# A change to a kernel

A Trainium2 kernel in Tile for eight cores. Each change is traced through the code before it is run; then its result is given, and at the end why.

## The inputs

From the reference program:

~~~python
D_MODEL = 1024
BATCH = 1
SEQ = 512
DEPTH = 2
D_MIX = D_MODEL
D_S5 = D_MIX // 2
S5_GROUP = 16
S5_GROUPS = D_S5 // S5_GROUP
S5_STATE = 64
DT_MIN = 0.001
DT_MAX = 0.1
D_GLA = D_MIX - D_S5
GLA_HEADS = 4
GLA_DV = D_GLA // GLA_HEADS
GLA_DK = GLA_DV // 2
GLA_KDIM = GLA_HEADS * GLA_DK
GLA_GATE_RANK = 16
GLA_GATE_NORM = 16.0
GLA_CHUNK = 64
D_IN = D_S5 + 2 * GLA_KDIM + 2 * D_GLA + GLA_GATE_RANK
D_FF = 256 * (-(-(8 * D_MODEL) // (3 * 256)))
EPS = 1e-6
kernel_name = "hymba_s5_gla_hybrid_trunk"
_drawn_inputs = setup_float32
def setup_float32(seed: int = 0) -> dict:
    key = jax.random.key(0)
    ks = jax.random.split(key, 22)
    n_idx = jnp.arange(S5_STATE, dtype=jnp.float32)
    lam_im = jnp.broadcast_to(jnp.pi * n_idx, (DEPTH, S5_GROUPS, S5_STATE))
    return {
        'x': _normal(ks[0], (BATCH, SEQ, D_MODEL), 1.0),
        'norm_mix': 1.0 + _normal(ks[1], (DEPTH, D_MODEL), 0.02),
        'w_in': _normal(ks[2], (DEPTH, D_MODEL, D_IN), D_MODEL ** -0.5),
        's5_lam_re': -0.5 + _normal(ks[3], (DEPTH, S5_GROUPS, S5_STATE), 0.01),
        's5_lam_im': lam_im + _normal(ks[4], (DEPTH, S5_GROUPS, S5_STATE), 0.01),
        's5_b_re': _normal(ks[5], (DEPTH, S5_GROUPS, S5_STATE, S5_GROUP), (2 * S5_GROUP) ** -0.5),
        's5_b_im': _normal(ks[6], (DEPTH, S5_GROUPS, S5_STATE, S5_GROUP), (2 * S5_GROUP) ** -0.5),
        's5_c_re': _normal(ks[7], (DEPTH, S5_GROUPS, S5_GROUP, S5_STATE), S5_STATE ** -0.5),
        's5_c_im': _normal(ks[8], (DEPTH, S5_GROUPS, S5_GROUP, S5_STATE), S5_STATE ** -0.5),
        's5_d': _normal(ks[9], (DEPTH, D_S5), 1.0),
        's5_log_step': jax.random.uniform(ks[10], (DEPTH, S5_GROUPS), jnp.float32,
                                          minval=math.log(DT_MIN), maxval=math.log(DT_MAX)),
        's5_w_glu': _normal(ks[11], (DEPTH, D_S5, D_S5), D_S5 ** -0.5),
        's5_b_glu': _normal(ks[12], (DEPTH, D_S5), 0.02),
        's5_out_norm': 1.0 + _normal(ks[13], (DEPTH, D_S5), 0.02),
        'gla_w_gate': _normal(ks[14], (DEPTH, GLA_GATE_RANK, GLA_KDIM), GLA_GATE_RANK ** -0.5),
        'gla_b_gate': _normal(ks[15], (DEPTH, GLA_KDIM), 0.1),
        'gla_out_norm': 1.0 + _normal(ks[16], (DEPTH, D_GLA), 0.02),
        'w_out': _normal(ks[17], (DEPTH, D_MIX, D_MODEL), D_MIX ** -0.5),
        'norm_ffn': 1.0 + _normal(ks[18], (DEPTH, D_MODEL), 0.02),
        'w_ffn_in': _normal(ks[19], (DEPTH, D_MODEL, 2 * D_FF), D_MODEL ** -0.5),
        'w_ffn_out': _normal(ks[20], (DEPTH, D_FF, D_MODEL), D_FF ** -0.5),
        'norm_final': 1.0 + _normal(ks[21], (D_MODEL,), 0.02),
    }
def setup_float32(seed=0):
    import zlib
    import numpy as np
    out = dict(_drawn_inputs(seed))
    spreads = {}
    factors = {'s5_lam_re': 8.0,
     's5_b_glu': 7.353,
     's5_out_norm': 3.119,
     'gla_out_norm': 5.718,
     'norm_ffn': 3.112,
     'norm_final': 2.749}
    for name, (base, spread) in spreads.items():
        noise = np.random.default_rng([zlib.crc32(name.encode()), seed]).standard_normal(out[name].shape)
        drawn = base * np.exp(spread * noise) if base else spread * noise
        out[name] = __import__('jax').numpy.asarray(drawn.astype(out[name].dtype))
    for name, factor in factors.items():
        out[name] = (out[name] * factor).astype(out[name].dtype)
    return out
def setup_inputs():
    return {k: jnp.asarray(v).astype(jnp.bfloat16) for k, v in setup_float32(0).items()}
~~~

## The kernel

This version passes the check below. Parts that the changes do not touch are left out, as marked.

~~~python
import heapq
import math
from concourse import mybir
import concourse.bass as bass
from concourse.masks import make_identity
A = mybir.ActivationFunctionType
O = mybir.AluOpType
BF = mybir.dt.bfloat16
F32 = mybir.dt.float32
GROUPS = [list(range(8))]
NL = 2
NH = 2
TB = 512 // NH
TR = TB // 8
L = 8
NC = TB // L
NP = TB // 128
FFT = [(0, 128), (128, 128), (256, 96)]
EPS = 1e-6
START = {"PE": 10.4, "DVE": 10.45, "ACT": 11.1, "POOL": 9.7}
HT_A, HT_B, S5_0 = 11.5, 13.6, 10.6
ACTSET = "natural_log_exp_and_others"
def input_shard_spec():
    ax = ("core_a", "core_b", "hbm")
    return {
        "s5_lam_re": (None, ax, None),
        "s5_lam_im": (None, ax, None),
# ... lines 28 to 37 left out
class Ev:
    def __init__(self):
        self.t, self.waiters = None, []
class Join:
    def __init__(self, *gens):
        self.gens = gens
class Node:
    def __init__(self, gen, parent, bias):
        self.gen, self.parent, self.bias, self.left, self.t = gen, parent, bias, 0, 0.0
NOWAIT = "nowait"
LAT = 0.15
class Order:
    def __init__(self):
        self.free = {}
        self.ready = self.end = 0.0
        self.evs = []
        self.heap, self.n = [], 0
    def note(self, eng, cost, lat=LAT):
        st = max(self.ready, self.free.get(eng, 0.0))
        self.free[eng] = st + cost
        self.last = st + cost
        self.end = max(self.end, st + cost + lat)
    def push(self, node, t):
        node.t = t
        self.n += 1
        heapq.heappush(self.heap, (t + node.bias, self.n, node))
    def set(self, ev):
        self.evs.append(ev)
    def run(self, *gens):
        for bias, g in gens:
            self.push(Node(g, None, bias), 0.0)
        while self.heap:
            _, _, node = heapq.heappop(self.heap)
            self.ready = self.end = self.last = node.t
            try:
                y = next(node.gen)
                done = False
            except StopIteration:
                y, done = None, True
            for ev in self.evs:
                ev.t = self.end
                for wnode in ev.waiters:
                    self.push(wnode, max(wnode.t, ev.t))
            self.evs = []
            if done:
                p = node.parent
                if p is not None:
                    p.left -= 1
                    p.t = max(p.t, self.end)
                    if p.left == 0:
                        self.push(p, p.t)
            elif isinstance(y, Join):
                node.left, node.t = len(y.gens), self.end
                for g in y.gens:
                    self.push(Node(g, node, node.bias), self.end)
            elif isinstance(y, Ev):
                if y.t is None:
                    node.t = self.end
                    y.waiters.append(node)
                else:
                    self.push(node, max(self.end, y.t))
            elif y is NOWAIT:
                self.push(node, self.last)
            else:
                self.push(node, self.end + (y or 0.0))
class Eng:
    def __init__(self, eng, name, order):
        self.eng, self.name, self.order, self.inst = eng, name, order, None
    def cost(self, fn, out, a, k):
        n = 1
        for d in out.shape[1:]:
            n *= d
        if self.name == "PE":
            return max(0.027, n * 0.6e-3), 0.22
        if self.name == "ACT":
            return 0.07 + n * 0.84e-3 + (0.09 if "bias" in k else 0.0), LAT
        if self.name == "POOL":
            return 0.26 + n * 1.25e-3, LAT
        aps = [out] + [x for x in a[1:] if hasattr(x, "dtype")]
        wide = any(x.dtype == F32 for x in aps)
        f = 2.0 if "scan" in fn else 1.0 if wide or "scalar_tensor" in fn else 0.5
        return (0.13 if "scalar_tensor" in fn else 0.068) + n * 1.04e-3 * f, LAT
    def __getattr__(self, name):
        fn = getattr(self.eng, name)
        def call(*a, **k):
            self.inst = fn(*a, **k)
            out = a[0] if a else k["out"]
            c, lat = self.cost(name, out, a, k)
            self.order.note(self.name, c, lat)
            return self.inst
        return call
class K:
    def __init__(self, tc, ins, out):
        self.tc, self.nc, self.ins, self.out = tc, tc.nc, ins, out
        nc = self.nc
        self.o = Order()
        self.v = Eng(nc.vector, "DVE", self.o)
        self.pe = Eng(nc.tensor, "PE", self.o)
        self.ac = Eng(nc.scalar, "ACT", self.o)
        self.po = Eng(nc.gpsimd, "POOL", self.o)
        self.slots, self.slotw = {}, {}
    def psum(self, shape, dt, kind, h):
        tag = f"{kind}_{h}"
        big = kind == "big"
        self.slots.setdefault(tag, 2 if big else 1)
        while not self.slots[tag]:
            ev = Ev()
            self.slotw.setdefault(tag, []).append(ev)
            yield ev
        self.slots[tag] -= 1
        return (self.pb if big else self.ps).tile(shape, dt, name=tag, tag=tag)
    def free(self, kind, h):
        tag = f"{kind}_{h}"
        self.slots[tag] += 1
        if self.slotw.get(tag):
            self.o.set(self.slotw[tag].pop(0))
    def act(self, out, in_, func, **kw):
        return self.ac.activation(out, in_, func, **kw)
    def f(self, shape, name):
        return self.w.tile(shape, F32, name=name)[:]
    def after(self, inst, anchor):
        self.tc.add_manual_dep(inst.ins, anchor.ins.name,
                               mybir.DependencyInfo(mybir.DependencyClass.Sync, mybir.DependencyReason.DATA), reason="pace")
    def small(self, eng, name, shape, src, dt=BF):
        t = self.w.tile(shape, dt, name=name)
        eng.dma_start(out=t[:], in_=src)
        return t
    def loads_first(self):
        nc, ins, w = self.nc, self.ins, self.w
# ... lines 167 to 170 left out
        self.xrow = [w.tile([TR, 1024], BF, name=f"xrow{h}") for h in range(NH)]
        for h in range(NH):
            sp.dma_start(out=self.xrow[h][:], in_=ins["x"][0, bass.ds(pid * TR + h * TB, TR), :])
        self.win = [w.tile([128, 8, 336], BF, name=f"win{l}") for l in range(NL)]
        self.wglu = [w.tile([128, 4, 512], BF, name=f"wglu{l}") for l in range(NL)]
        self.wffo = [w.tile([128, 3, 1024], BF, name=f"wffo{l}") for l in range(NL)]
# ... lines 177 to 181 left out
    def loads_pool(self):
        ins, po = self.ins, self.nc.gpsimd
        self.bpar = [self.small(po, f"b{n}", [128, NL * 2, 16], ins[f"s5_b_{n}"].rearrange("l (j g) p h -> (g p) (l j) h", j=2)) for n in ("re", "im")]
        self.cnat = [self.small(po, f"c{n}nat", [128, 64], ins[f"s5_c_{n}"].rearrange("l g h p -> (l g h) p")) for n in ("re", "im")]
    def loads_second(self):
        ins, w, sp = self.ins, self.w, self.nc.sync
        small = self.small
        for _ in self.load_win(0):
            pass
        self.grow = w.tile([24, 128], BF, name="grow")
        sp.dma_start(out=self.grow[0:16], in_=ins["norm_ffn"].rearrange("l (k p) -> (l k) p", p=128))
        sp.dma_start(out=self.grow[16:24], in_=ins["norm_final"].rearrange("(k p) -> k p", p=128))
        self.wgate = w.tile([80, NL, 64], BF, name="wgate")
# ... lines 195 to 197 left out
        self.bglu = w.tile([1, NL, 512], BF, name="bglu")
# ... lines 199 to 201 left out
    def load_win(self, l):
# ... lines 203 to 212 left out
        ):
            s = src[:, :, 2048:2064] if off is None else src[:, :, bass.ds(off, n)]
            yield self.nc.sync.dma_start(out=self.win[l][:, :, dst:dst + n], in_=s)
    def load_glu(self, l):
        yield self.nc.sync.dma_start(out=self.wglu[l][:], in_=self.ins["s5_w_glu"][l].rearrange("(p g) n -> p g n", g=4))
    def load_out(self, l):
        self.wout.append(self.w.tile([128, 8, 1024], BF, name="wout"))
        for z in (1, 0):
            src = self.ins["w_out"][l, z * 512:(z + 1) * 512].rearrange("(p g) n -> p g n", g=4)
            for q in range(2):
                yield self.nc.sync.dma_start(out=self.wout[l][:, 4 * z + 2 * q:4 * z + 2 * q + 2, :], in_=src[:, 2 * q:2 * q + 2])
    def load_ffi(self, l):
        self.wffi.append(self.w.tile([128, 8, 704], BF, name="wffi"))
        src = self.ins["w_ffn_in"][l].rearrange("(k p) n -> p k n", p=128)
        for q in range(2):
            for z in range(2):
                yield self.nc.sync.dma_start(out=self.wffi[l][:, 4 * q:4 * q + 4, z * 352:(z + 1) * 352],
                                             in_=src[:, 4 * q:4 * q + 4, bass.ds(self.pid * 352 + z * 2816, 352)])
    def load_ffo(self, l):
        for kt, (m0, mn) in enumerate(FFT):
            yield self.nc.sync.dma_start(out=self.wffo[l][0:mn, kt, :], in_=self.ins["w_ffn_out"][l, m0:m0 + mn, :])
    def paced(self, loads, cost, gap):
        for i in loads:
            if self.v.inst is not None:
                self.after(i, self.v.inst)
            o = self.o
            o.ready += 2.0
            o.note("DMA", cost, 0.0)
            o.end = max(o.last - 2.0, o.ready - 2.0)
            yield gap
    def loader(self):
        yield self.evHT[1]
        yield from self.paced(self.load_glu(0), 1.6, 0.0)
        yield from self.paced(self.load_out(0), 1.6, 0.0)
        yield from self.paced(self.load_ffi(0), 1.1, 0.4)
        yield from self.paced(self.load_ffo(0), 0.7, 0.4)
        yield from self.paced(self.load_win(1), 0.75, 1.0)
        yield from self.paced(self.load_glu(1), 1.6, 2.0)
        yield from self.paced(self.load_ffo(1), 0.7, 1.5)
        yield self.evrows
        yield from self.paced(self.load_out(1), 1.6, 2.0)
        yield self.evffn
        yield from self.paced(self.load_ffi(1), 1.1, 1.5)
    def consts(self):
# ... lines 257 to 259 left out
        self.ident = w.tile([128, 128], BF, name="ident")
        make_identity(nc, self.ident[:])
        NK = L + 1 + NC + 1
        self.kvec = w.tile([128, NK], F32, name="kvec")
        g.iota(self.kvec[:, 0:L + 1], pattern=[[1, L + 1]], base=0, channel_multiplier=0, allow_small_or_imprecise_dtypes=True)
        g.iota(self.kvec[:, L + 1:NK], pattern=[[L, NC + 1]], base=0, channel_multiplier=0, allow_small_or_imprecise_dtypes=True)
        self.loads_pool()
        self.ones = w.tile([128, 128], BF, name="ones")
        v.memset(self.ones[:], 1.0)
        self.epsc = w.tile([128, 1], F32, name="epsc")
        v.memset(self.epsc[:], EPS)
        self.lnq = w.tile([128, 1], F32, name="lnq")
        v.memset(self.lnq[:], math.log(0.125))
        Ep = w.tile([128, 2, 2, L, 64], BF, name="Ep")
        Bp = w.tile([128, 2, 2, 64], BF, name="Bp")
        Hps = [w.tile([128, 2, 2, L + 1, 64], BF, name=f"Hp{l}") for l in range(NL)]
# ... lines 276 to 279 left out
        self.rst = w.tile([64, TB], F32, name="rst")
        self.hones = w.tile([128, 128], BF, name="hones")
        self.maskf = w.tile([128, 128], F32, name="maskf")
        self.mask = w.tile([128, NP, 128], mybir.dt.uint16, name="mask")
        self.scm = [w.tile([128, NP, 128], BF, name=f"scm{h}") for h in range(NH)]
        self.vpad = [w.tile([128, NP, 2, 64], BF, name=f"vpad{h}") for h in range(NH)]
        self.V = {(l, h): w.tile([128, 4, NC + 1], F32, name=f"V{l}{h}") for l in range(NL) for h in range(NH)}
        self.PdX = {(l, h): w.tile([64, 64, 2 * NP + 1], F32, name=f"PdX{l}{h}") for l in range(NL) for h in range(NH)}
        self.dec = [w.tile([64, 64, 2 * NP + 1], F32, name=f"dec{h}") for h in range(NH)]
# ... lines 289 to 306 left out
    def consts_last(self):
        g = self.nc.gpsimd
        g.memset(self.rst[:], 1.0)
        g.memset(self.rst[:].rearrange("p (c t) -> p c t", t=64)[:, :, 0:1], 0.0)
        for h in range(NH):
            g.memset(self.scm[h][:], 0.0)
            g.memset(self.vpad[h][:], 0.0)
    def now(self, gen):
        try:
            next(gen)
        except StopIteration as e:
            return e.value
        raise RuntimeError("would wait")
    def startup(self):
        nc, w, f = self.nc, self.w, self.f
        v, pe, ac, po = self.v, self.pe, self.ac, self.po
        J = NL * 2
        K1, NK = L + 1, L + 1 + NC + 1
        kv_ = self.kvec
        lst = w.tile([128, NL, 2], BF, name="lst")
# ... lines 327 to 341 left out
        def x_in(h):
            pt = self.now(self.psum([128, 8, TR], BF, "y2", h))
            for k in range(8):
                pe.transpose(pt[:, k, :], self.xrow[h][:, k * 128:(k + 1) * 128], self.ident[0:TR, 0:TR])
            x0 = w.tile([128, 8, TR], F32, name=f"x0{h}")
            v.tensor_copy(x0[:], pt[:])
            self.free("y2", h)
            self.x[h] = x0
        def x_sq(h):
            sqx[h] = w.tile([128, 8, TR], BF, name=f"sqx{h}")
            v.tensor_tensor(sqx[h][:], self.x[h][:], self.x[h][:], O.mult)
        def x_sum(h):
            pss = self.now(self.psum([128, TR], F32, "y1", h))
            for i in range(8):
                pe.matmul(pss[:], lhsT=self.ones[:], rhs=sqx[h][:, i, :], start=(i == 0), stop=(i == 7))
            r = rx[h] = w.tile([128, TR], F32, name=f"rsx{h}")
            self.act(r[:], pss[:], A.Ln, scale=1.0 / 1024, bias=self.epsc[:])
            self.free("y1", h)
            self.act(r[:], r[:], A.Exp, scale=-0.5)
        def x_gain(h):
            xgx[h] = w.tile([128, 8, TR], F32, name=f"xgx{h}")
            po.tensor_tensor(xgx[h][:], self.x[h][:], self.normmix[:, 0].unsqueeze(2).broadcast_to([128, 8, TR]), O.mult)
        def x_out(h):
            ho = w.tile([128, 8, TR], BF, name=f"hox{h}")
            v.tensor_tensor(ho[:], xgx[h][:], rx[h][:].unsqueeze(1).broadcast_to([128, 8, TR]), O.mult)
            HT = self.wk.tile([128, 8, 8, TR], BF, name=f"b4_{h}", bufs=2)
            self.gather(HT[:].rearrange("p r k t -> p r (k t)"), ho[:].rearrange("p k t -> p (k t)"), f"s{h}", 1.46, repeat="R p f -> S p R f")
            self.HT[h] = HT
# ... lines 370 to 372 left out
        M, TW = 12582912.0, 6.283185
        def angles(nm, k0, k1):
            n = k1 - k0
            ph = f([128, 2, J, n], f"s_ph{nm}")
            rn = f([128, 2, J, n], f"s_rn{nm}")
            v.tensor_tensor(ph[:, 0], th.unsqueeze(2).broadcast_to([128, J, n]), kv_[:, k0:k1].unsqueeze(1).broadcast_to([128, J, n]), O.mult)
            v.tensor_scalar(ph[:, 1], ph[:, 0], 0.25, None, O.add)
            v.tensor_scalar(rn, ph, M, M, O.add, O.subtract)
            v.tensor_tensor(ph, ph, rn, O.subtract)
            self.act(ph, ph, A.Sin, scale=TW)
            return ph[:, 0], ph[:, 1]
# ... lines 384 to 420 left out
        def bc(a, n):
            return a.unsqueeze(2).broadcast_to([128, J, n])
        BB = f([128, 2, J, 16], "s_BB")
# ... lines 424 to 434 left out
        for n in range(2):
            cd = w.tile([128, 2, 64], BF, name=f"cdup{n}")
# ... lines 437 to 449 left out
        def part(ri):
            eng = (v, po)[ri]
            yield from self.s5_e(0, ri, eng)
            yield Join(self.s5_g(0, ri), self.s5_h(0, ri, eng))
# ... lines 454 to 469 left out
    def s5_mod(self):
# ... lines 471 to 482 left out
        for l in range(NL):
# ... lines 484 to 486 left out
            self.act(b, self.bgate[:, l:l + 1], A.Copy, scale=-1.0)
            self.bg.append((a, b))
    def cmul(self, eng, dst, l, nk, X, Y, nX, nY, ri, rev=False):
        Ar, Ai = self.pw[0:2]
# ... lines 491 to 494 left out
        p1 = self.w.tile([128, 2, L + 1, 16], F32, name="cm1", bufs=2)
        p2 = self.w.tile([128, 2, L + 1, 16], F32, name="cm2", bufs=2)
        x, y = (X, Y) if ri == 0 else (nY, nX)
        eng.tensor_tensor(p1[:, :, 0:nk], a_r, x[:, js].unsqueeze(2).broadcast_to(shp), O.mult)
        yield NOWAIT
        eng.tensor_tensor(p2[:, :, 0:nk], a_i, y[:, js].unsqueeze(2).broadcast_to(shp), O.mult)
        yield NOWAIT
        for g2 in range(2):
            rows = slice(64 * g2, 64 * g2 + 64)
            for j in range(2):
                c0 = (2 * j + g2) * 16
                d = dst[rows, j, ri, 0:nk, c0:c0 + 16]
                eng.tensor_tensor(d[:, ::-1, :] if rev else d, p1[rows, j, 0:nk], p2[rows, j, 0:nk],
                                  O.subtract if ri == 0 else O.add)
                yield NOWAIT
    def s5_bp(self, l):
        BB, Bp = self.pw[2], self.pads[l][2]
        for j in range(2):
            for g2 in range(2):
                rows = slice(64 * g2, 64 * g2 + 64)
                c0 = (2 * j + g2) * 16
                self.ac.copy(Bp[rows, j, :, c0:c0 + 16], BB[rows, :, 2 * l + j, :])
    def s5_e(self, l, ri, eng):
        BB, E = self.pw[2], self.pads[l][1]
        yield from self.cmul(eng, E, l, L, BB[:, 0], BB[:, 1], BB[:, 0], BB[:, 1], ri, rev=True)
    def s5_h(self, l, ri, eng):
        cT, ncT = self.cw
        yield from self.cmul(eng, self.pads[l][0], l, L + 1, cT[:, 0], cT[:, 1], ncT[:, 0], ncT[:, 1], ri)
    def s5_g(self, l, ri):
        Ep = self.pads[l][1]
        pt = yield from self.psum([128, 2, L // 2, 128], BF, "big", 1)
        for j in range(2):
            for s4 in range(L // 2):
                self.pe.transpose(pt[:, j, s4, :], Ep[:, j, ri, 2 * s4:2 * s4 + 2, :].rearrange("p s c -> p (s c)"), self.ident[:])
        yield
        for j in range(2):
            (self.ac.copy if j == 0 else self.v.tensor_copy)(self.G[l][:, j, ri], pt[:, j])
        self.free("big", 1)
        self.gleft[l] -= 1
        if self.gleft[l] == 0:
            self.o.set(self.evG[l])
        yield
    def s5_kl(self, l):
        w, v = self.w, self.v
        Hp, Ep, Bp = self.pads[l]
        pk = yield from self.psum([64, L, 64], F32, "y2", 1)
        n = 0
        for j in range(2):
            for ri in range(2):
                self.pe.matmul(pk[:], lhsT=Bp[:, j, ri, :], rhs=Hp[:, j, ri, 0:L, :], start=(n == 0), stop=(n == 3))
                n += 1
        yield
        KL = w.tile([64, L, 64], BF, name=f"KL{l}")
        self.ac.copy(KL[:, 1:], pk[:, 1:])
        dc = self.f([64, 1], f"s_dc{l}")
        v.tensor_copy(dc, self.dcol[:, l:l + 1])
        v.scalar_tensor_tensor(KL[:, 0, :], self.ident[0:64, 0:64], dc, pk[:, 0, :], O.mult, O.add)
        self.free("y2", 1)
        self.H.append(Hp)
        self.KL.append(KL)
        self.o.set(self.evK[l])
        yield
    def free_p1(self, h):
        self.p1left[h] -= 1
        if self.p1left[h] == 0:
            self.free("big", h)
    def rstd(self, sq, n, nt, ones, h, nm, T=TR):
        nc = self.nc
        pss = yield from self.psum([128, T], F32, "y1", h)
        for i in range(nt):
            self.pe.matmul(pss[:], lhsT=ones[:], rhs=sq[:, i, :], start=(i == 0), stop=(i == nt - 1))
        yield
        r = self.wk.tile([128, T], F32, name=f"rs_{nm}{h}")
        self.act(r[:], pss[:], A.Ln, scale=1.0 / n, bias=self.epsc[:])
        self.free("y1", h)
        self.act(r[:], r[:], A.Exp, scale=-0.5)
        yield
        return r
    def sigmoid_of(self, out, x, shape, nm):
        t = self.wk.tile(shape, F32, name=f"sg_{nm}")
        self.act(t[:], x, A.Exp, scale=-1.0)
        yield
        self.act(t[:], t[:], A.Ln, bias=1.0)
        yield
        self.act(out, t[:], A.Exp, scale=-1.0)
        yield
    def gather(self, out_ap, in_ap, stream, cost, rearrange=None, repeat=None, sizes=None):
        tc = self.tc
        with tc.collective(replica_groups=GROUPS, shared_outs=[out_ap], sems=1, stream=stream) as cc:
            (recv,) = cc.sems
            inc = cc.remote_dma_broadcast_einops(out_ap, in_ap, remote_sem=recv, rearrange=rearrange, repeat=repeat, sizes=sizes)
            cc.wait_inc(recv, inc, acquire=[out_ap])
        self.o.ready += 0.5
        self.o.note("DMA", cost, 0.35)
    def norm_send(self, h, gain):
        nc, v = self.nc, self.v
        x = self.x[h]
        sq = self.wk.tile([128, 8, TR], BF, name=f"sq{h}")
        self.act(sq[:], x[:], A.Square)
        xg = self.wk.tile([128, 8, TR], F32, name=f"xg{h}")
        self.po.tensor_tensor(xg[:], x[:], gain.unsqueeze(2).broadcast_to([128, 8, TR]), O.mult)
        yield 0.0 if h < 0 else -0.35
        r = yield from self.rstd(sq, 1024, 8, self.ones, h, "n")
        ho = self.wk.tile([128, 8, TR], BF, name=f"ho{h}")
        v.tensor_tensor(ho[:], xg[:], r[:].unsqueeze(1).broadcast_to([128, 8, TR]), O.mult)
        yield
        return ho
    def norm_ag(self, h, gain):
        ho = yield from self.norm_send(h, gain)
        HT = self.wk.tile([128, 8, 8, TR], BF, name=f"b4_{h}", bufs=2)
        self.gather(HT[:].rearrange("p r k t -> p r (k t)"), ho[:].rearrange("p k t -> p (k t)"), f"s{h}", 1.46,
                    repeat="R p f -> S p R f")
        self.HT[h] = HT
        yield
    def mixer(self, l, h):
        nc, pb = self.nc, self.pb
        W = self.win[l]
        HT = self.HT[h]
        p1 = yield from self.psum([128, 2, TB], F32, "big", h)
        p2 = yield from self.psum([128, 2, TB], F32, "big", h)
        pq, pug, pkv = p1[:, 0], p1[:, 1], p2[:, 0]
        def proj(p, c0, m):
            for k in range(8):
                self.pe.matmul(p[0:m].rearrange("p (r t) -> p r t", r=8), lhsT=W[:, k, c0:c0 + m], rhs=HT[:, :, k, :],
                                 start=(k == 0), stop=(k == 7))
        evq, evu, evk = Ev(), Ev(), Ev()
        def pe_in():
            for p, c0, m, ev in ((pq, 0, 80, evq), (pug, 80, 128, evu), (pkv, 208, 128, evk)):
                proj(p, c0, m)
                self.o.set(ev)
                yield NOWAIT
        ymg = self.wk.tile([64, 8, 2, TR], BF, name=f"ymg{h}")
        self.p1left = self.p1left or {}
        self.p1left[h] = 2
        mix = self.wk.tile([128, 8, TR], BF, name=f"mix{h}")
        evy, evg = Ev(), Ev()
        def br_gla():
            yield from self.mix_gla(l, h, pq, p2, evq, evk)
            yield from self.rows_gla(l, h, mix, evg)
        def br_s5():
            yield from self.mix_s5(l, h, pug, ymg, evu, evy)
            yield from self.rows_s5(l, h, mix)
        def br_gate():
            yield evy
            yield from self.rows_gate(l, h, evg)
        yield Join(pe_in(), br_gla(), br_s5(), br_gate())
        yield from self.rows(l, h, mix)
    def mix_s5(self, l, h, pug, ymg, ev, evy):
        nc, v, wk, ps = self.nc, self.v, self.wk, self.ps
        yield ev
        uT = wk.tile([128, TB], BF, name=f"uT{h}")
        v.tensor_copy(uT[0:64], pug[0:64])
# ... lines 647 to 650 left out
        yield
        yield self.evG[l]
        u2 = uT[:].rearrange("p (c s) -> p c s", s=L)
        uv = u2[0:64]
# ... lines 655 to 661 left out
        py = yield from self.psum([64, TB], F32, "y2", h)
        yv = py[:].rearrange("p (c s) -> p c s", s=L)
        for k in range(L):
            self.pe.matmul(yv[:, :, k:], lhsT=self.KL[l][:, k, :], rhs=uv[:, :, 0:L - k], start=(k == 0), stop=False,
                             skip_group_check=True)
        yield
        V = self.V[l, h]
# ... lines 669 to 673 left out
        t1 = wk.tile([128, 2, 2, NC + 1], F32, name=f"m1{h}")
        t2 = wk.tile([128, 2, 2, NC + 1], F32, name=f"m2{h}")
# ... lines 676 to 682 left out
        Wt = wk.tile([128, 2, 2, NC + 1], F32, name=f"Wt{h}")
# ... lines 684 to 689 left out
        X = wk.tile([128, 2, 2, NC + 1], BF, name=f"X{h}")
# ... lines 691 to 707 left out
        yr = wk.tile([128, 4, 2, TR], BF, name=f"yr{h}")
# ... lines 709 to 713 left out
    def mix_gla(self, l, h, pq, p2, evq, evk):
# ... lines 715 to 717 left out
        gl = wk.tile([80, TB], BF, name=f"gl{h}")
# ... lines 719 to 723 left out
        zc = wk.tile([64, TB], F32, name=f"zc{h}")
# ... lines 725 to 729 left out
        kvn = wk.tile([128, TB], BF, name=f"kvn{h}")
        self.ac.copy(kvn[64:128], pkv[64:128])
        yield
        nl = wk.tile([64, TB], F32, name=f"nl{h}")
        v.scalar_tensor_tensor(nl[:], pg, nbg, zc[:], O.subtract, O.max, reverse0=True)
        cum = wk.tile([64, TB], F32, name=f"cum{h}")
        v.tensor_tensor_scan(cum[:], self.rst[:], nl[:], 0.0, O.mult, O.add)
        yield
        eq = wk.tile([64, TB], F32, name=f"eq{h}")
        ek = wk.tile([64, TB], F32, name=f"ek{h}")
        dec = self.dec[h]
        self.act(ek[:], cum[:], A.Exp, scale=1.0 / 16)
        self.act(eq[:], cum[:], A.Exp, scale=-1.0 / 16, bias=self.lnq[0:64])
        self.act(dec[:, :, 1:], cum[:].rearrange("p (c t) -> p c t", t=64)[:, :, 63].unsqueeze(1).broadcast_to([64, 64, 2 * NP]),
                 A.Exp, scale=-1.0 / 16)
        yield
        qd = wk.tile([64, TB], BF, name=f"qd{h}")
        v.tensor_tensor(kvn[0:64], pkv[0:64], ek[:], O.mult)
        self.free("big", h)
        yield
        pT = yield from self.psum([128, NP, 128], BF, "y1", h)
# ... lines 751 to 754 left out
        yield
        psc = yield from self.psum([128, NP, 128], F32, "big", h)
        for i in range(NP):
            self.pe.matmul(psc[:, i, :], lhsT=kvn[0:64, i * 128:(i + 1) * 128], rhs=qd[:, i * 128:(i + 1) * 128],
                             start=True, stop=True)
        kvT = wk.tile([128, NP, 128], BF, name=f"kvT{h}")
        self.ac.copy(kvT[:], pT[:])
        vpad = self.vpad[h]
        v.tensor_copy(vpad[0:64, :, 0, :], pT[0:64, :, 64:128])
        v.tensor_copy(vpad[64:128, :, 1, :], pT[64:128, :, 64:128])
        self.free("y1", h)
        yield
        scm = self.scm[h]
        v.copy_predicated(scm[:], self.mask[:], psc[:])
        self.free("big", h)
        pP = yield from self.psum([64, 2 * NP, 64], F32, "y1", h)
        for i in range(NP):
            self.pe.matmul(pP[:, 2 * i:2 * i + 2, :], lhsT=kvT[:, i, 0:64], rhs=vpad[:, i], start=True, stop=True)
        yield
        po = yield from self.psum([64, TB], F32, "big", h)
        for i in range(NP):
            self.pe.matmul(po[:, i * 128:(i + 1) * 128], lhsT=kvT[:, i, 64:128], rhs=scm[:, i, :], start=(i == 0), stop=False,
                             skip_group_check=True)
        NS = 2 * NP + 1
        PdX = self.PdX[l, h]
        v.tensor_tensor(PdX[:, :, 1:].rearrange("p v c -> p c v"), pP[:], dec[:, :, 1:].rearrange("p v c -> p c v"), O.mult)
        self.free("y1", h)
        yield
        yield self.evS[l, h]
        SX = wk.tile([64, 64, NS], BF, name=f"SX{h}")
        v.tensor_tensor_scan(SX[:].rearrange("p v c -> p (v c)"), dec[:].rearrange("p v c -> p (v c)"),
                             PdX[:].rearrange("p v c -> p (v c)"), 0.0, O.mult, O.add)
        yield
        for c in range(2 * NP):
            self.pe.matmul(po[:, c * 64:(c + 1) * 64], lhsT=SX[:, :, c], rhs=qd[:, c * 64:(c + 1) * 64],
                             start=False, stop=(c == 2 * NP - 1), skip_group_check=True)
        if h + 1 < NH:
            self.po.tensor_copy(self.PdX[l, h + 1][:, :, 0:1], SX[:, :, NS - 1:])
            self.o.set(self.evS[l, h + 1])
            self.o.end = self.o.last - 0.2
        yield
        og = wk.tile([64, 8, TR], BF, name=f"og{h}")
        self.ac.copy(og[:].rearrange("p s t -> p (s t)"), po[:])
        self.free("big", h)
        yield
        ogr = wk.tile([128, 4, TR], BF, name=f"ogr{h}")
        self.gather(ogr[:], og[:], f"s{h}", 0.1, rearrange="R (h g) S f -> S (R h) g f", sizes=dict(h=16))
        self.ogr[h] = ogr
        yield
    def rows_s5(self, l, h, mix):
# ... lines 805 to 808 left out
        y2 = wk.tile(shp, F32, name=f"y2{h}")
        v.scalar_tensor_tensor(y2[:], yr, c * 0.044715, yr, O.mult, O.mult)
        yield
        v.scalar_tensor_tensor(y2[:], y2[:], c, yr, O.add, O.mult)
        yield
        v.tensor_scalar(y2[:], y2[:], -40.0, None, O.max)
        yield
        sg = wk.tile(shp, BF, name=f"sgy{h}")
        yield from self.sigmoid_of(sg[:], y2[:], shp, f"a{h}")
        yg = wk.tile(shp, BF, name=f"yg{h}")
# ... lines 819 to 821 left out
        for m in range(4):
            for g in range(4):
                self.pe.matmul(pgl[:, m, :], lhsT=self.wglu[l][:, g, m::4], rhs=yg[:, g, :], start=(g == 0), stop=False)
            self.pe.matmul(pgl[:, m, :], lhsT=self.bglu[0:1, l, m::4], rhs=self.ones[0:1, 0:TR], start=False, stop=True)
        yield
        gc = wk.tile(shp, F32, name=f"gc{h}")
        v.tensor_scalar(gc[:], pgl[:], -40.0, None, O.max)
        self.free("y2", h)
        yield
        sg2 = wk.tile(shp, BF, name=f"sgu{h}")
        yield from self.sigmoid_of(sg2[:], gc[:], shp, f"b{h}")
        ya = wk.tile(shp, BF, name=f"ya{h}")
        v.tensor_tensor(ya[:], yg[:], sg2[:], O.mult)
        yield
        sq = wk.tile(shp, BF, name=f"sqy{h}")
        v.tensor_tensor(sq[:], ya[:], ya[:], O.mult)
        yb = wk.tile(shp, BF, name=f"yb{h}")
# ... lines 839 to 850 left out
    def rows_gate(self, l, h, evg):
        wk, po = self.wk, self.po
        shp = [128, 4, TR]
        gcl = wk.tile(shp, BF, name=f"gcl{h}")
        po.tensor_scalar(gcl[:], self.yr[h][:, :, 1, :], -40.0, None, O.max)
        yield
        sg3 = wk.tile(shp, BF, name=f"sgg{h}")
        yield from self.sigmoid_of(sg3[:], gcl[:], shp, f"c{h}")
        gg = wk.tile(shp, F32, name=f"gg{h}")
        po.tensor_tensor(gg[:], gcl[:], sg3[:], O.mult)
        po.tensor_tensor(gg[:], gg[:], self.ggla[:, l].unsqueeze(2).broadcast_to(shp), O.mult)
        self.gg[h] = gg
        self.o.set(evg)
        yield
    def rows_gla(self, l, h, mix, evg):
# ... lines 866 to 868 left out
        sqo = wk.tile(shp, BF, name=f"sqo{h}")
# ... lines 870 to 872 left out
        oa = wk.tile(shp, F32, name=f"oa{h}")
# ... lines 874 to 877 left out
    def rows(self, l, h, mix):
        v, wk = self.v, self.wk
        pw = self.pw_[h]
        for k in range(4, 8):
            for m in range(8):
                self.pe.matmul(pw[:, m, :], lhsT=self.wout[l][:, k, m * 128:(m + 1) * 128], rhs=mix[:, k, :],
                                 start=False, stop=(k == 7 and m == 7), skip_group_check=True)
        yield
        x2 = wk.tile([128, 8, TR], F32, name=f"xb{h}")
        v.tensor_tensor(x2[:], self.x[h][:], pw[:], O.add)
        self.free("y2", h)
        self.x[h] = x2
        yield
    def ffn(self, l, h):
        nc, v, wk, ps, pb = self.nc, self.v, self.wk, self.ps, self.pb
        W = self.wffi[l]
        HT = self.HT[h]
        hs = []
        def tile_in(m0, mn):
            p = yield from self.psum([128, 2, TB], F32, "big", h)
            for z in range(2):
                for k in range(8):
                    self.pe.matmul(p[0:mn, z].rearrange("p (r t) -> p r t", r=8),
                                     lhsT=W[:, k, z * 352 + m0:z * 352 + m0 + mn], rhs=HT[:, :, k, :],
                                     start=(k == 0), stop=(k == 7))
            return p
        def silu(p, m0, mn):
            m = m0 // 128
            gc = wk.tile([128, TB], BF, name=f"fgc{h}", bufs=2)
            v.tensor_scalar(gc[0:mn], p[0:mn, 0], -40.0, None, O.max)
            yield
            t = wk.tile([128, TB], F32, name=f"ft{h}", bufs=2)
            s = wk.tile([128, TB], BF, name=f"fs{h}", bufs=2)
            self.act(t[0:mn], gc[0:mn], A.Exp, scale=-1.0)
            yield
            self.act(t[0:mn], t[0:mn], A.Ln, bias=1.0)
            yield
            self.act(s[0:mn], t[0:mn], A.Exp, scale=-1.0)
            yield
            v.tensor_tensor(s[0:mn], s[0:mn], gc[0:mn], O.mult)
            yield
            hh = wk.tile([128, TB], BF, name=f"fh{m}{h}")
            v.tensor_tensor(hh[0:mn], s[0:mn], p[0:mn, 1], O.mult)
            self.free("big", h)
            hs.append((hh, m, mn))
            yield
        def pe_in():
            for m0, mn in FFT:
                p = yield from tile_in(m0, mn)
                jobs.append((p, m0, mn))
                self.o.set(evs[m0 // 128])
                yield NOWAIT
        def post(n):
            yield evs[n]
            yield from silu(*jobs[n])
        jobs, evs = [], [Ev() for _ in FFT]
        yield Join(pe_in(), post(0), post(1), post(2))
        msg = wk.tile([128, 8, 8, TR], BF, name=f"b4_{h}", bufs=2)
        outs, evo = [], [Ev() for _ in range(4)]
        def pe_out():
            for b in range(4):
                p = yield from self.psum([128, 2, TB], F32, "big", h)
                for z in range(2):
                    m = 2 * b + z
                    for hh, kt, mn in hs:
                        self.pe.matmul(p[:, z], lhsT=self.wffo[l][0:mn, kt, m * 128:(m + 1) * 128], rhs=hh[0:mn],
                                       start=(kt == 0), stop=(kt == 2))
                outs.append(p)
                self.o.set(evo[b])
                yield NOWAIT
        def evac():
            for b in range(4):
                yield evo[b]
                p = outs[b]
                o = msg[:, :, 2 * b:2 * b + 2, :].rearrange("p s m t -> p m s t")
                i = p[:].rearrange("p m (s t) -> p m s t", s=8)
                if b % 2 == 0:
                    self.ac.copy(o, i)
                else:
                    v.tensor_copy(o, i)
                self.free("big", h)
                yield 0.0 if b == 3 else NOWAIT
        yield Join(pe_out(), evac())
        rcv = wk.tile([128, 8, 8, TR], BF, name=f"b4_{h}", bufs=2)
# ... lines 962 to 968 left out
        x2 = wk.tile([128, 8, TR], F32, name=f"xa{h}")
        v.tensor_tensor(x2[:], self.x[h][:], pr[:], O.add)
        self.free("y2", h)
        self.x[h] = x2
        yield
    def final(self, h):
        nc, v, wk, ps = self.nc, self.v, self.wk, self.ps
        ho = yield from self.norm_send(h, self.normfin)
        J = 128 // TR
# ... lines 978 to 982 left out
        on = wk.tile([128, 1024 // J], BF, name=f"on{h}")
        v.tensor_copy(on[:], pt[:].rearrange("p k d -> p (k d)"))
        self.free("y2", h)
        yield
        ov = wk.tile([128, 8, 1024 // J], BF, name=f"b4_{h}", bufs=2)
        self.gather(ov[:], on[:], f"s{h}", 1.46, repeat="R p f -> S p R f")
        dst = self.out[0, h * TB:(h + 1) * TB, :].rearrange("(r t) (j d) -> j t r d", r=8, j=J)
        for j in range(J):
            eng = nc.sync if j % 2 == 0 else nc.scalar
            eng.dma_start(out=dst[j], in_=ov[j * TR:(j + 1) * TR])
    def block(self, h):
        for l in range(NL):
            yield from self.mixer(l, h)
            if h == NH - 1 and l == 0:
                self.o.set(self.evrows)
                yield NOWAIT
            yield from self.norm_ag(h, self.normffn[:, l])
            yield from self.ffn(l, h)
            if h == NH - 1 and l == 0:
                self.o.set(self.evffn)
                yield NOWAIT
            if l + 1 < NL:
                yield from self.norm_ag(h, self.normmix[:, l + 1])
            else:
                yield from self.final(h)
    def s5_weights(self):
        for l in range(NL):
            self.G.append(self.w.tile([128, 2, 2, L // 2, 128], BF, name=f"G{l}"))
        yield S5_0
        yield from self.s5_first()
        po = self.po
        for l in range(1, NL):
            po.memset(self.pads[l][0][:], 0.0)
            yield
            for ri in range(2):
                yield from self.s5_e(l, ri, po)
            for ri in range(2):
                yield from self.s5_h(l, ri, po)
            self.s5_bp(l)
            yield self.evrows
            for ri in range(2):
                yield from self.s5_g(l, ri)
            yield from self.s5_kl(l)
    def stream(self, h):
        yield self.evHT[h]
        yield from self.block(h)
    def run(self):
        nc, tc = self.nc, self.tc
        E = mybir.EngineType
        self.G, self.H, self.KL, self.evG, self.evK = [], [], [], [Ev() for _ in range(NL)], [Ev() for _ in range(NL)]
        self.p1left, self.gleft = None, [2] * NL
        self.evV = {(l, h): Ev() for l in range(NL) for h in range(NH)}
        self.evS = {(l, h): Ev() for l in range(NL) for h in range(NH)}
        for l in range(NL):
            self.evV[l, 0].t = self.evS[l, 0].t = 0.0
        self.HT, self.evHT, self.evrows, self.evffn = [None] * NH, [Ev() for _ in range(NH)], Ev(), Ev()
        self.yr, self.ogr, self.gg, self.pw_ = [None] * NH, [None] * NH, [None] * NH, [None] * NH
        o = self.o
        with tc.sbuf_pool(name="w", bufs=1) as self.w, tc.sbuf_pool(name="wk", bufs=1) as self.wk, \
                tc.psum_pool(name="pb", bufs=2) as self.pb, tc.psum_pool(name="ps", bufs=1) as self.ps:
            nc.scalar.preload_act_table_set(ACTSET)
            self.loads_first()
            self.consts()
            self.loads_second()
            self.consts_late()
            with tc.manual_schedule(engines={E.PE, E.DVE, E.Activation, E.Pool}):
                self.startup()
                o.evs = []
                o.free = dict(START)
                for ev, t in ((self.evHT[0], HT_A), (self.evHT[1], HT_B)):
                    ev.t = t
                o.run((0, self.stream(0)), (0, self.stream(1)), (0, self.s5_weights()), (0, self.loader()))
def kernel(tc, ins, outs):
    K(tc, ins, outs[0]).run()
~~~

## The check

Each version is built for the chip and then run in the instruction-level simulator with its race detector on. The run must end, and the outputs must be finite and agree with the reference within bounds. A version can fail by a data race, a semaphore race, a deadlock, NaN or inf, wrong values, a read of memory that it has not written, or a refusal by the build. The simulator fills memory that was never written with NaN and refuses most reads of bytes that still belong to an earlier tile. Tile gives a tile its slot at its first write; tiles of one tag take their slots in the order in which the code first writes them, while other ready work may be reordered; a deadlock over slots is found when the kernel is built.

## Change 1, to the kernel above

~~~diff
--- before.py
+++ after.py
@@ -42,64 +42,88 @@
     def __init__(self, *gens):
         self.gens = gens
 class Node:
-    def __init__(self, gen, parent, bias):
-        self.gen, self.parent, self.bias, self.left, self.t = gen, parent, bias, 0, 0.0
+    def __init__(self, gen, parent, prio, t, lazy=False):
+        self.gen, self.parent, self.prio, self.left, self.t, self.lazy = gen, parent, prio, 0, t, lazy
+        self.ops, self.y, self.done = None, None, False
 NOWAIT = "nowait"
 LAT = 0.15
 class Order:
     def __init__(self):
         self.free = {}
-        self.ready = self.end = 0.0
+        self.ready = self.end = self.last = 0.0
         self.evs = []
-        self.heap, self.n = [], 0
+        self.nodes = []
+        self.cur = None
     def note(self, eng, cost, lat=LAT):
         st = max(self.ready, self.free.get(eng, 0.0))
         self.free[eng] = st + cost
         self.last = st + cost
         self.end = max(self.end, st + cost + lat)
-    def push(self, node, t):
-        node.t = t
-        self.n += 1
-        heapq.heappush(self.heap, (t + node.bias, self.n, node))
+    def do(self, fn, eng=None):
+        if self.cur is None:
+            fn()
+        else:
+            self.cur.append((eng, fn))
     def set(self, ev):
-        self.evs.append(ev)
+        self.do(lambda: self.evs.append(ev))
+    def add(self, node):
+        self.nodes.append(node)
+        if not node.lazy:
+            self.collect(node)
+    def collect(self, node):
+        self.cur = node.ops = []
+        try:
+            node.y = next(node.gen)
+        except StopIteration:
+            node.y, node.done = None, True
+        self.cur = None
+    def start(self, node):
+        if node.ops:
+            for eng, _ in node.ops:
+                if eng is not None:
+                    return max(node.t, self.free.get(eng, 0.0))
+        return node.t
     def run(self, *gens):
-        for bias, g in gens:
-            self.push(Node(g, None, bias), 0.0)
-        while self.heap:
-            _, _, node = heapq.heappop(self.heap)
+        for prio, lazy, g in gens:
+            self.add(Node(g, None, prio, 0.0, lazy))
+        while self.nodes:
+            node = min(self.nodes, key=lambda n: (self.start(n), n.prio))
+            self.nodes.remove(node)
+            if node.lazy:
+                self.ready = node.t
+                self.collect(node)
             self.ready = self.end = self.last = node.t
-            try:
-                y = next(node.gen)
-                done = False
-            except StopIteration:
-                y, done = None, True
+            for _, fn in node.ops:
+                fn()
             for ev in self.evs:
                 ev.t = self.end
-                for wnode in ev.waiters:
-                    self.push(wnode, max(wnode.t, ev.t))
+                for w in ev.waiters:
+                    w.t = max(w.t, ev.t)
+                    self.add(w)
             self.evs = []
-            if done:
+            y = node.y
+            if node.done:
                 p = node.parent
                 if p is not None:
                     p.left -= 1
                     p.t = max(p.t, self.end)
                     if p.left == 0:
-                        self.push(p, p.t)
+                        self.add(p)
             elif isinstance(y, Join):
                 node.left, node.t = len(y.gens), self.end
-                for g in y.gens:
-                    self.push(Node(g, node, node.bias), self.end)
+                end = self.end
+                for i, g in enumerate(y.gens):
+                    self.add(Node(g, node, node.prio + 0.01 * i, end))
             elif isinstance(y, Ev):
+                node.t = self.end
                 if y.t is None:
-                    node.t = self.end
                     y.waiters.append(node)
                 else:
-                    self.push(node, max(self.end, y.t))
-            elif y is NOWAIT:
-                self.push(node, self.last)
+                    node.t = max(node.t, y.t)
+                    self.add(node)
             else:
-                self.push(node, self.end + (y or 0.0))
+                node.t = self.last if y is NOWAIT else self.end + (y or 0.0)
+                self.add(node)
 class Eng:
     def __init__(self, eng, name, order):
         self.eng, self.name, self.order, self.inst = eng, name, order, None
@@ -108,7 +132,7 @@
         for d in out.shape[1:]:
             n *= d
         if self.name == "PE":
-            return max(0.027, n * 0.6e-3), 0.22
+            return max(0.03, n * 0.56e-3), 0.22
         if self.name == "ACT":
             return 0.07 + n * 0.84e-3 + (0.09 if "bias" in k else 0.0), LAT
         if self.name == "POOL":
@@ -120,11 +144,12 @@
     def __getattr__(self, name):
         fn = getattr(self.eng, name)
         def call(*a, **k):
-            self.inst = fn(*a, **k)
             out = a[0] if a else k["out"]
             c, lat = self.cost(name, out, a, k)
-            self.order.note(self.name, c, lat)
-            return self.inst
+            def go():
+                self.inst = fn(*a, **k)
+                self.order.note(self.name, c, lat)
+            self.order.do(go, self.name)
         return call
 class K:
     def __init__(self, tc, ins, out):
@@ -148,9 +173,11 @@
         return (self.pb if big else self.ps).tile(shape, dt, name=tag, tag=tag)
     def free(self, kind, h):
         tag = f"{kind}_{h}"
-        self.slots[tag] += 1
-        if self.slotw.get(tag):
-            self.o.set(self.slotw[tag].pop(0))
+        def go():
+            self.slots[tag] += 1
+            if self.slotw.get(tag):
+                self.o.evs.append(self.slotw[tag].pop(0))
+        self.o.do(go)
     def act(self, out, in_, func, **kw):
         return self.ac.activation(out, in_, func, **kw)
     def f(self, shape, name):
@@ -235,10 +262,12 @@
         for i in loads:
             if self.v.inst is not None:
                 self.after(i, self.v.inst)
-            o = self.o
-            o.ready += 2.0
-            o.note("DMA", cost, 0.0)
-            o.end = max(o.last - 2.0, o.ready - 2.0)
+            def go():
+                o = self.o
+                o.ready += 2.0
+                o.note("DMA", cost, 0.0)
+                o.end = max(o.last - 2.0, o.ready - 2.0)
+            self.o.do(go)
             yield gap
     def loader(self):
         yield self.evHT[1]
@@ -530,9 +559,11 @@
         for j in range(2):
             (self.ac.copy if j == 0 else self.v.tensor_copy)(self.G[l][:, j, ri], pt[:, j])
         self.free("big", 1)
-        self.gleft[l] -= 1
-        if self.gleft[l] == 0:
-            self.o.set(self.evG[l])
+        def go():
+            self.gleft[l] -= 1
+            if self.gleft[l] == 0:
+                self.o.evs.append(self.evG[l])
+        self.o.do(go)
         yield
     def s5_kl(self, l):
         w, v = self.w, self.v
@@ -555,9 +586,11 @@
         self.o.set(self.evK[l])
         yield
     def free_p1(self, h):
-        self.p1left[h] -= 1
-        if self.p1left[h] == 0:
-            self.free("big", h)
+        def go():
+            self.p1left[h] -= 1
+            if self.p1left[h] == 0:
+                self.free("big", h)
+        self.o.do(go)
     def rstd(self, sq, n, nt, ones, h, nm, T=TR):
         nc = self.nc
         pss = yield from self.psum([128, T], F32, "y1", h)
@@ -580,12 +613,15 @@
         yield
     def gather(self, out_ap, in_ap, stream, cost, rearrange=None, repeat=None, sizes=None):
         tc = self.tc
-        with tc.collective(replica_groups=GROUPS, shared_outs=[out_ap], sems=1, stream=stream) as cc:
-            (recv,) = cc.sems
-            inc = cc.remote_dma_broadcast_einops(out_ap, in_ap, remote_sem=recv, rearrange=rearrange, repeat=repeat, sizes=sizes)
-            cc.wait_inc(recv, inc, acquire=[out_ap])
-        self.o.ready += 0.5
-        self.o.note("DMA", cost, 0.35)
+        def go():
+            with tc.collective(replica_groups=GROUPS, shared_outs=[out_ap], sems=1, stream=stream) as cc:
+                (recv,) = cc.sems
+                inc = cc.remote_dma_broadcast_einops(out_ap, in_ap, remote_sem=recv, rearrange=rearrange, repeat=repeat, sizes=sizes)
+                cc.wait_inc(recv, inc, acquire=[out_ap])
+            self.o.note("POOL", 0.1, 0.0)
+            self.o.ready = self.o.last + 0.75
+            self.o.note("DMA", cost, 0.4)
+        self.o.do(go, "POOL")
     def norm_send(self, h, gain):
         nc, v = self.nc, self.v
         x = self.x[h]
@@ -617,10 +653,12 @@
             for k in range(8):
                 self.pe.matmul(p[0:m].rearrange("p (r t) -> p r t", r=8), lhsT=W[:, k, c0:c0 + m], rhs=HT[:, :, k, :],
                                  start=(k == 0), stop=(k == 7))
+                if k == 3:
+                    yield NOWAIT
         evq, evu, evk = Ev(), Ev(), Ev()
         def pe_in():
             for p, c0, m, ev in ((pq, 0, 80, evq), (pug, 80, 128, evu), (pkv, 208, 128, evk)):
-                proj(p, c0, m)
+                yield from proj(p, c0, m)
                 self.o.set(ev)
                 yield NOWAIT
         ymg = self.wk.tile([64, 8, 2, TR], BF, name=f"ymg{h}")
@@ -791,7 +829,6 @@
         if h + 1 < NH:
             self.po.tensor_copy(self.PdX[l, h + 1][:, :, 0:1], SX[:, :, NS - 1:])
             self.o.set(self.evS[l, h + 1])
-            self.o.end = self.o.last - 0.2
         yield
         og = wk.tile([64, 8, TR], BF, name=f"og{h}")
         self.ac.copy(og[:].rearrange("p s t -> p (s t)"), po[:])
@@ -900,6 +937,8 @@
                     self.pe.matmul(p[0:mn, z].rearrange("p (r t) -> p r t", r=8),
                                      lhsT=W[:, k, z * 352 + m0:z * 352 + m0 + mn], rhs=HT[:, :, k, :],
                                      start=(k == 0), stop=(k == 7))
+                    if k % 4 == 3 and (k, z) != (7, 1):
+                        yield NOWAIT
             return p
         def silu(p, m0, mn):
             m = m0 // 128
@@ -987,6 +1026,7 @@
         ov = wk.tile([128, 8, 1024 // J], BF, name=f"b4_{h}", bufs=2)
         self.gather(ov[:], on[:], f"s{h}", 1.46, repeat="R p f -> S p R f")
         dst = self.out[0, h * TB:(h + 1) * TB, :].rearrange("(r t) (j d) -> j t r d", r=8, j=J)
+        yield
         for j in range(J):
             eng = nc.sync if j % 2 == 0 else nc.scalar
             eng.dma_start(out=dst[j], in_=ov[j * TR:(j + 1) * TR])
@@ -1051,6 +1091,6 @@
                 o.free = dict(START)
                 for ev, t in ((self.evHT[0], HT_A), (self.evHT[1], HT_B)):
                     ev.t = t
-                o.run((0, self.stream(0)), (0, self.stream(1)), (0, self.s5_weights()), (0, self.loader()))
+                o.run((0, False, self.stream(0)), (1, False, self.stream(1)), (2, False, self.s5_weights()), (3, True, self.loader()))
 def kernel(tc, ins, outs):
     K(tc, ins, outs[0]).run()
~~~

### Trace

1. Hunks in order.
 - `Node`: gains `prio, t, lazy`, and fields `ops, y, done`.
 - `Order`: heap replaced by `nodes`. `do` records `(eng, fn)` while `cur` is a list and runs at once otherwise. `collect` advances a generator one segment; `start` reads the first engine in a segment; `run` picks the least `(start, prio)`.
 - `cost`: new PE constants, timing only.
 - `Eng.call`: issue moves into `go` and the call returns None.
 - `free`, `paced`, `s5_g`, `free_p1`, `gather`: bookkeeping or the collective moves into `go`.
 - `proj` and `tile_in`: `yield NOWAIT` inside accumulation groups (banks of tags `big_0`, `big_1`).
 - `mix_gla`: the `o.end` line is removed.
 - `final`: a `yield` before the output DMAs.
 - `run`: priorities 0, 1, 2, 3, with the loader lazy.
 No new tile, shape or semaphore appears.

2. Does deferral break the order of instructions in one generator? A segment runs through `for _, fn in node.ops: fn()` in recorded order. The next segment is collected by `self.add(node)` only after that loop. So each generator's instructions reach the builder in code order. `go` in `Eng.call` closes over `a`, `k`, `c`, `lat`, local to each call; no loop variable is shared. The copies in `free`, `gather` and `s5_g` close over function locals, and `cost` in `paced` is constant for its generator.

3. Which instructions still issue at collection? The printed ones are `nc.sync.dma_start` in the loads and the DMAs in `final`. The loads sit in the lazy node: `if node.lazy: self.ready = node.t; self.collect(node)`, so they issue on selection, and `self.after(i, self.v.inst)` sees a DVE instruction already issued. In `final`, `ov` is written by the deferred `gather`. Without a break the DMAs would be issued before it; the added `yield` ends that segment, the gather's `go` runs, and only then is the DMA loop collected.

4. Are events set too early? `set` goes through `do`, so `ev.t` is given after the producing segment has issued. `outs.append(p)` and `jobs.append` happen at collection, but their readers wait for `evo[b]` and `evs[n]`. `self.yr`, `self.gg` and `self.ogr` are read behind `evy` or `evg`, or in the same generator. In `run`, `y.t is None` is tested after the segment's functions, so an event set meanwhile is not lost.

5. Slots. `psum` decrements at collection; `free` increments at execution. May a segment wait for its own free? If it collects `free` and then meets `not self.slots[tag]`, its event is already in `slotw`; its own `go` pops it, `ev.t` is set, and the node is added again. That closes.

6. Early claims: `stream(1)` yields `evHT[1]`, whose `t` is 13.6, and `add` collects at once. `mixer(0, 1)` thus takes both `big_1` slots near the start of the loop, before `s5_g(0, ri)` asks for one. Can `evG[0]` then never come? p2 is freed after `v.tensor_tensor(qd...)`/`kvn`, before any event of s5. p1 is freed by two `free_p1` calls whose lines are left out. Later `po` holds one `big_1` slot over `yield self.evS[l, h]`, which comes from stream 0's GLA branch on `big_0`. That leaves one slot of `big_1` for `s5_g`. So even on p2's slot alone the transposes make progress: late, but no cycle. The same holds at l=1, where the holders are `ffn(0,1)` tiles freed by `silu` or `evac`.

7. Correction to a detail of step 6: the line `v.tensor_tensor(kvn[0:64], pkv[0:64], ek[:], O.mult)` is the one before `self.free("big", h)`; the conclusion stands.

8. Accumulation split in `tile_in`. One tile is [128, 2, 256] fp32 = 2048 bytes, one bank. Yields fall at (z=0,k=3), (0,7), (1,3); the last, (7,1), is excluded. Between them other PE work may issue. The Trainium skill's PSUM page says a starting matmul clears bits over the whole bank on the quadrants it writes. Does anything else write this bank? The other tiles are in other banks: 4 for `big`, 4 for `y1`/`y2`, total 8. z=1 starts after z=0 has ended. So no bits are lost.

9. Split in `proj`. `pq = p1[:, 0]` and `pug = p1[:, 1]` share a bank, but `pe_in` runs them one after the other. p2 is sharper: `mix_gla` takes p2 whole, and `pg` has no PSUM allocation in the printed part, so the gate product probably lies in `p2[:, 1]`. Could its starting matmul fall between pkv's k=3 and k=4, clear bits on partitions 0-63 and lose half the sum?

10. Run it with relative times. Each matmul costs 256*0.56e-3 = 0.143, so a half is 0.57. After pq ends at 0, pug's halves end at 0.57 and 1.15 and pkv's at 1.72 and 2.29. The gate node needs at least evq (0.22) plus a copy, about 0.45, so it is ready no earlier than about 0.67. After each half `pe_in` has `node.t = self.last`, equal to PE's free time T. The gate's start is `max(node.t, T)`, never below T. On a tie `n.prio` decides: the Join gives `pe_in` prio +0 and `br_gla` +0.01. If the other stream takes PE between, T rises for both and the tie still goes to `pe_in`. So a gate segment beginning on PE issues after pkv's k=7. A segment beginning on another engine with the matmul behind it would not be covered; those lines are left out, though each printed chain yields between a copy and the product using it.

11. The copy out of pq now issues between pug's halves, in one bank. Tile serializes two engines on a bank, and the skill's PSUM page allows a synchronised read in mid-group; pq's sum is complete and the read changes no bits. Whether the group check minds is not shown.

12. `hs` order: `pe_out` relies on kt 0, 1, 2 for `start`/`stop`. `post(0)` starts about 2.3 earlier than `post(1)`, has lower prio on ties, and `tile_in` for the third tile needs a slot that `post(0)` frees. The order stays 0, 1, 2. The same wait orders `fgc`, `ft`, `fs` (bufs 2) across three tiles.

13. Loader against readers: `self.wout[0]` is appended about 15.2 and its four loads run to about 20; `rows` comes after GLA, a gather and normalisation, well later. `wffi[0]` goes out about 21-27, before `ffn(0,0)`, which follows a whole `norm_ag`. For l=1, `evrows` and `evffn` release the loads while stream 0 is still early in its next mixer. Those margins rest on estimates.

14. Collectives: `go` carries the whole `with` block and tags it POOL; order is the same on all cores because every core runs one program. In `final`, scalar DMAs for h=0 wait on a gather whose inputs are all issued earlier, so no cycle arises.

15. Weighing. No certain fault is found. The riskiest new access is the break at `if k == 3` in `proj` against the gate product in p2; were a gate segment beginning on PE ready between the halves, `min(self.nodes, key=lambda n: (self.start(n), n.prio))` with `pe_in` first in the Join would still put it behind them. Residual doubt lies in left-out lines that may issue directly, and in load timing. The forecast is that the version passes.

Verdict before the run: it passes the check (chance of passing: 75 in 100).

### Result

The version passed the check.

## Why change 1 passed

A near version read memory that it had not written, or went out of bounds:

~~~text
concourse.bass_interp.WorkerFailure: Worker process crashed during simulation: 1 (exit code 1), 2 (exit code 1), 3 (exit code 1), 4 (exit code 1), 5 (exit code 1), 6 (exit code 1), 7 (exit code 1), 8 (exit code 1)
Worker 1 raised RuntimeError: Attempt to read data for sbuf tensor b4_0_2418 (id: 377) accessed memory that's uninitialized
(The other workers' errors are in this exception's `raised`, and on stderr.)
~~~

From that version to this one:

~~~diff
--- before.py
+++ after.py
@@ -1027,4 +1027,5 @@
         self.gather(ov[:], on[:], f"s{h}", 1.46, repeat="R p f -> S p R f")
         dst = self.out[0, h * TB:(h + 1) * TB, :].rearrange("(r t) (j d) -> j t r d", r=8, j=J)
+        yield
         for j in range(J):
             eng = nc.sync if j % 2 == 0 else nc.scalar
~~~

`gather` now puts its whole `with tc.collective(...)` block into `go` and records it through `self.o.do(go, "POOL")`, so in `final` it reaches the builder only when `run` executes the collected segment. The output copies in `final`, `eng.dma_start(out=dst[j], in_=ov[j * TR:(j + 1) * TR])`, use `nc.sync` and `nc.scalar` directly and are traced as soon as the generator advances. The added `yield` ends the segment after `gather`: `for _, fn in node.ops: fn()` then traces the collective, and only the next `collect` reaches the copies. So `ov` has its writer, with `acquire=[out_ap]`, before its readers. `cc.wait_inc` executes nothing and holds no engine here: it announces a count, and of the reads and writes of `ov` only those that this core traces after it wait for that count.

The near version differs only by that `yield`. Its copies were traced before any write of `ov`, so nothing made them wait for the collective, and the simulator stopped with "sbuf tensor b4_0_2418 ... accessed memory that's uninitialized". Four kinds of tile share the name `b4_0` in the printed code. The one read is `ov` of h=0: up to the last segment of `final` in stream 0 both versions trace the same instructions, and the other `b4_0` tiles belong to earlier segments of that stream.

The rule, that a read traced ahead of its writer does not wait for it, agrees with the message. In the kernel before the change, `gather` ran at once, ahead of the copies.

On a chip. No chip run of this version is shown, and a pass in the simulator leaves that open.

The trace in hindsight. The forecast was right. Step 3 decided it: "Without a break the DMAs would be issued before it; the added `yield` ends that segment". The near run confirms exactly this. The run refutes no step that the verdict rests on. The last sentence but one of step 13 is loose: `evrows` is set when stream 1 ends `mixer(0, 1)`, and the code does not show that stream 0 is already in its next mixer then. Recounted: one [128, 2, 256] fp32 tile is 2048 bytes; four matmuls of 0.143 make 0.57; the loader appends `wout` at 15.2.

Steps 6, 9, 10, 11 and 13 rested in part on left-out lines or estimates: the `free_p1` calls, the place of the gate product, the group check and the load margins. The pass shows that none of these became a fault in the simulator; it does not show where the gate product lies. Step 15 ranked the break in `proj` as riskiest, while the one place with a run against it is `final`.

To carry over. When a change defers some instructions behind a recorder, list every call that still issues directly and check that a segment boundary puts each deferred writer of its operands ahead of it.
